# A change to a kernel

A Trainium2 kernel in raw Bass. Each change is traced through the code before it is run; then its result is given, and at the end why.

## The inputs

From the reference program:

~~~python
D_MODEL = 1024
BATCH = 1
SEQ = 128
DEPTH = 2
DEC_BATCH = 1
DEC_SEQ = 512
PAST_LEN = 128
GRID_W = 64
Q_BLOCK = 128
ROPE_THETA = 10000.0
DIFF_HEADS = 4
DIFF_HEAD_DIM = 64
DIFF_V_DIM = 2 * DIFF_HEAD_DIM
DIFF_QK_WIDTH = DIFF_HEADS * 2 * DIFF_HEAD_DIM
DIFF_WIDTH = DIFF_HEADS * DIFF_V_DIM
GQA_HEADS = 8
GQA_KV_HEADS = 2
GQA_HEAD_DIM = 64
GQA_GROUP = GQA_HEADS // GQA_KV_HEADS
GQA_WIDTH = GQA_HEADS * GQA_HEAD_DIM
GQA_KV_WIDTH = GQA_KV_HEADS * GQA_HEAD_DIM
FOURIER_GROUPS = 4
FOURIER_GROUP_DIM = 128
FOURIER_WIDTH = FOURIER_GROUPS * FOURIER_GROUP_DIM
N_BRANCH = 3
BRANCH_WIDTH = 512
IN_SIZES = (DIFF_QK_WIDTH, DIFF_QK_WIDTH, DIFF_WIDTH, GQA_WIDTH, GQA_KV_WIDTH, GQA_KV_WIDTH,
            FOURIER_WIDTH, N_BRANCH * D_MODEL)
IN_COLS = sum(IN_SIZES)
PEER_HEADS = 8
PEER_KEYS = 128
PEER_EXPERTS = PEER_KEYS * PEER_KEYS
PEER_QUERY_DIM = 128
PEER_HALF = PEER_QUERY_DIM // 2
PEER_TOPK = 16
PEER_CHUNK = 128
DEEPNORM_ALPHA = (2 * DEPTH) ** 0.25
def setup_inputs(seed: int = 0) -> dict:
    key = jax.random.key(seed)
    ks = jax.random.split(key, 24)
    def nrm(k, shape, scale):
        return jax.random.normal(k, shape, jnp.float32) * scale
    d = D_MODEL
    return {
        'x_prompt': nrm(ks[0], (BATCH, SEQ, d), 1.0),
        'x_sample': nrm(ks[1], (DEC_BATCH, DEC_SEQ, d), 1.0),
        'cache_diff_k': nrm(ks[2], (DEC_BATCH, DEPTH, PAST_LEN, DIFF_HEADS, 2 * DIFF_HEAD_DIM), 1.0),
        'cache_diff_v': nrm(ks[3], (DEC_BATCH, DEPTH, PAST_LEN, DIFF_HEADS, DIFF_V_DIM), 1.0),
        'cache_gqa_k': nrm(ks[4], (DEC_BATCH, DEPTH, PAST_LEN, GQA_KV_HEADS, GQA_HEAD_DIM), 1.0),
        'cache_gqa_v': nrm(ks[5], (DEC_BATCH, DEPTH, PAST_LEN, GQA_KV_HEADS, GQA_HEAD_DIM), 1.0),
        'c': nrm(ks[6], (DEC_BATCH, d), 1.0),
        'c_ctx': nrm(ks[7], (d,), 1.0),
        'w_mod': nrm(ks[8], (DEPTH, d, 6 * d), 0.5 * d ** -0.5),
        'b_mod': nrm(ks[9], (DEPTH, 6 * d), 0.01),
        'w_in': nrm(ks[10], (DEPTH, d, IN_COLS), d ** -0.5),
        'diff_lam': nrm(ks[11], (DEPTH, 4, DIFF_HEAD_DIM), 0.1),
        'diff_norm_g': 1.0 + nrm(ks[12], (DEPTH, DIFF_V_DIM), 0.01),
        'q_norm_g': 1.0 + nrm(ks[13], (DEPTH, GQA_HEAD_DIM), 0.01),
        'k_norm_g': 1.0 + nrm(ks[14], (DEPTH, GQA_HEAD_DIM), 0.01),
        'w_branch': nrm(ks[15], (DEPTH, N_BRANCH, BRANCH_WIDTH, d), DEEPNORM_BETA * BRANCH_WIDTH ** -0.5),
        'w_out': nrm(ks[16], (DEPTH, d, d), DEEPNORM_BETA * d ** -0.5),
        'ln_g': 1.0 + nrm(ks[17], (DEPTH, 2, d), 0.01),
        'ln_b': nrm(ks[18], (DEPTH, 2, d), 0.01),
        'peer_wq': nrm(ks[19], (DEPTH, d, PEER_HEADS * PEER_QUERY_DIM), d ** -0.5),
        'peer_subkeys': nrm(ks[20], (DEPTH, PEER_HEADS, 2, PEER_KEYS, PEER_HALF), PEER_HALF ** -0.5),
        'peer_u': nrm(ks[21], (DEPTH, PEER_EXPERTS, d), d ** -0.5),
        'peer_v': nrm(ks[22], (DEPTH, PEER_EXPERTS, d), DEEPNORM_BETA),
    }
def setup_inputs(seed=0):
    import zlib
    import numpy as np
    out = dict(_drawn_inputs(seed))
    spreads = {}
    factors = {'cache_diff_k': 7.599,
     'cache_diff_v': 7.265,
     'cache_gqa_k': 8.0,
     'cache_gqa_v': 8.0,
     'b_mod': 3.993,
     'diff_lam': 8.0,
     'diff_norm_g': 8.0,
     'q_norm_g': 8.0,
     'k_norm_g': 5.68}
    for name, (base, spread) in spreads.items():
        noise = np.random.default_rng([zlib.crc32(name.encode()), seed]).standard_normal(out[name].shape)
        drawn = base * np.exp(spread * noise) if base else spread * noise
        out[name] = __import__('jax').numpy.asarray(drawn.astype(out[name].dtype))
    for name, factor in factors.items():
        out[name] = (out[name] * factor).astype(out[name].dtype)
    return out
~~~

## The kernel

This version passes the check below. Parts that the changes do not touch are left out, as marked.

~~~python
from contextlib import ExitStack
from dataclasses import dataclass
import concourse.bass as bass
from concourse import mybir
from concourse.alu_op_type import AluOpType as ALU
F32 = mybir.dt.float32
F32R = mybir.dt.float32r
U32 = mybir.dt.uint32
BF16 = mybir.dt.bfloat16
ACT = mybir.ActivationFunctionType
AX = mybir.AxisListType
P = 128
D = 1024
KC = D // P
LAYERS = 2
NT = 5
T = NT * P
TILES = ((0, 1, 2), (3, 4))
# ... lines 19 to 33 left out
COLUMNS_AFTER = {2: 2, 5: 3, 8: 4, 10: 5}
# ... lines 35 to 55 left out
N_MOD = 24
N_COL = 6
N_HT = 15
N_HTV = 5
N_XT = 20
# ... lines 61 to 71 left out
N_MG = 48
# ... lines 73 to 84 left out
N_QUAD = ND * QUADS
CODE = 32
# ... lines 87 to 93 stand in the diff
assert all((i + 1) * (j + 1) > TOPK or any(a <= i < a + n and j < w for a, n, w in RECTANGLES)
           for i in range(TOPK) for j in range(TOPK))
# ... lines 96 to 98 left out
PER_TURN = 16
# ... lines 100 to 107 stand in the diff
    pairs: object
    whole: object
# ... lines 110 to 124 left out
def layer_at(l, per_layer, n):
    return l * per_layer + n
def trunk(nc, weights, u_rows, v_rows, consts, match_in, x_in, cond, bcol, rows, lnrows, cache_k, cache_v, x_wait,
          y, new_dk, new_dv, new_gk, new_gv, gate_matrix, gate_splits, code_rows):
    ctx = ExitStack()
    with ctx:
        def sem(name):
            return ctx.enter_context(nc.semaphore(name))
        slab_floats = 53200
        slab_at = -(-nc.sbuf_base // 32) * 32
        ctx.enter_context(nc.sbuf_tensor("slab", [P, slab_floats], F32))
        def at(name, shape, offset, dt=F32):
            size = 1
            for s in shape:
                size *= s
            size = size // 2 if dt == BF16 else size
            assert offset + size <= slab_floats, (name, offset, size)
            t = nc.alloc_sbuf_tensor_at(name, [P] + list(shape), dt, offset=slab_at + 4 * offset)
            return t, offset + -(-size // 8) * 8
        o = 0
        const, o = at("const", [NCONST], o)
        row_at = o
        row, o = at("row", [512], o)
        sidx, _ = at("sidx", [NS, P], row_at, U32)
        sgate, _ = at("sgate", [NS, P], row_at + NS * P)
        bc, o = at("bc", [48], o)
        modc, o = at("modc", [48, 2], o)
# ... lines 152 to 154 left out
        mv, o = at("mv", [NT, 2], o)
        var, o = at("var", [64], o)
# ... lines 157 to 163 stand in the diff
        rneg, o = at("rneg", [2], o)
        steps_at = o
        steps, _ = at("steps", [TOPK, TOPK], steps_at, BF16)
# ... lines 167 to 171 left out
        hT, o = at("hT", [KC, T], o)
# ... lines 173 to 176 left out
        ring_lo, _ = at("ring_lo", [RING, SLOT], ring_at, F32R)
        hT_lo, _ = at("hT_lo", [KC, T], ht_at, F32R)
# ... lines 179 to 197 left out
        ckb, _ = at("ckb", [640], ck_at)
        tmp_at = ck_at + 1024
        o = tmp_at
        lamp, _ = at("lamp", [2, 64], tmp_at + 4096)
        xn, _ = at("xn", [NT, D], z_at)
        sq, _ = at("sq", [2560], tmp_at)
        ring_4, _ = at("ring_4", [SLOT], ck_at + SLOT)
        ring_4_lo, _ = at("ring_4_lo", [SLOT], ck_at + SLOT, F32R)
        rot, _ = at("rot", [4, 1024], tmp_at)
        in_hi = [at("in_hi0", [SLOT], f_at, F32R)[0],
                 at("in_hi1", [SLOT], tmp_at + 4224, F32R)[0]]
        acs, _ = at("acs", [2, 2, 512], tmp_at)
# ... lines 210 to 216 left out
        oall, _ = at("oall", [NT, 512], z_at)
        mT, t = of_group("mT", KC, k_at)
        sq_out, _ = at("sq_out", [2560], k_at + KC * COLS[0])
        brT, _ = of_group("brT", 8, q_at)
        diag, _ = at("diag", [2, KC, P], t)
        x_mix = x
# ... lines 223 to 225 left out
        mT_lo, _ = of_group("mT_lo", KC, k_at, F32R)
        brT_hi, _ = of_group("brT_hi", 8, q_at, F32R)
        fT_hi, _ = of_group("fT_hi", 4, f_at, F32R)
# ... lines 229 to 235 stand in the diff
        q2_at = o
        qT2, _ = at("qT2", [8, COLS[1]], o)
# ... lines 238 to 247 left out
        code, _ = at("code", [CODE, P], cand_at, BF16)
# ... lines 249 to 254 left out
        sif16, _ = at("sif16", [16, TOPK, TOPK], score_at, BF16)
        cand16, _ = at("cand16", [16, TOPK, TOPK], cand_at, BF16)
# ... lines 257 to 262 left out
        pif, _ = at("pif", [2, P], o, BF16)
# ... lines 264 to 270 left out
        qT2_a, _ = at("qT2_a", [8, COLS[0]], k_at)
        keys_a, _ = at("keys_a", [HEADS, P], f_at)
        work_a, _ = at("work_a", [16, P], q_at)
# ... lines 274 to 276 left out
        cand16_a, _ = at("cand16_a", [16, TOPK, TOPK], cand_a, BF16)
        small_a = cand_a + SLOT
        assert t <= small_a
        sif16_a, _ = at("sif16_a", [16, TOPK, TOPK], arena, BF16)
# ... lines 281 to 302 left out
        mixed, _ = at("mixed", [ND, D], got_at)
        lnr2, _ = at("lnr2", [2, D], half_at[0])
# ... lines 305 to 327 left out
        PS = ctx.enter_context(nc.psum_tensor("PS", [P, 8 * 512], F32))
        def bank(b, a=0, e=512):
            return PS[:, b * 512 + a:b * 512 + e]
# ... lines 331 to 342 left out
        slot_full = [sem(f"slot_full{i}") for i in range(RING + 1)]
# ... lines 344 to 349 stand in the diff
        kv_stored = sem("kv_stored")
# ... lines 351 to 353 left out
        mod_full = sem("mod_full")
# ... lines 355 to 361 stand in the diff
        row_ready = sem("row_ready")
# ... lines 363 to 365 left out
        xT_full = sem("xT_full")
        hT_ready = sem("hT_ready")
        hT_vector = sem("hT_vector")
# ... lines 369 to 378 left out
        lam_sum = sem("lam_sum")
        lam_exp = sem("lam_exp")
# ... lines 381 to 393 left out
        x_away = sem("x_away")
        x_back = [sem(f"x_back{t}") for t in range(NT)]
# ... lines 396 to 408 left out
        mg_full = sem("mg_full")
# ... lines 410 to 448 left out
        got_used = sem("got_used")
# ... lines 450 to 452 left out
        layer_done = sem("layer_done")
        y_stored = sem("y_stored")
# ... lines 455 to 463 left out
        for g in range(2):
            merges = []
            for n in range(6):
                done = 24 * g + 4 * n
# ... lines 468 to 493 left out
        def _(sp):
# ... lines 495 to 501 left out
            def load_hi(l, g):
                if g < 2:
                    sp.wait_ge(out_full, layer_at(l, N_OUT, out_step(0, g + 3)))
                else:
                    sp.wait_ge(mg_full, layer_at(l, N_MG, 24 + 2 * (g - 1)))
# ... lines 507 to 513 left out
            with sp.Fori(0, LAYERS) as l:
# ... lines 515 to 558 left out
                def store_gates(b0, b1, done):
                    sp.dma_start(gate_matrix.rearrange("b p (g n) -> p b g n", g=2 * ND)[:, b0:b1, 2 * ND - 1, :],
                                 stg[:, 1, b0:b1, :, :].rearrange("p b j t -> p b (j t)")).then_inc(done, 16)
# ... lines 562 to 602 left out
                for s in range(2 * NB - 3, 2 * NB):
# ... lines 604 to 608 left out
                    load(l, PEER + s)
                    if s < 2 * NB - 1:
# ... lines 611 to 633 stand in the diff
                    nc.gpsimd.tensor_tensor(ring_lo[:, p, :], ring[:, p, :], in_hi[k % 2][:, :].bitcast(F32),
                                            ALU.subtract).then_inc(in_lo_ready, 1)
                pool.wait_ge(blk_ready, layer_at(l, N_BLK, 2))
                pool.dma_start(one(new_gk).rearrange("o p n -> (o p) n"), zk[:, 0, :]).then_inc(kv_stored, 16)
                pool.wait_ge(z_ready, layer_at(l, N_Z, 5 * 9))
                pool.dma_start(one(new_dk).rearrange("o p n -> (o p) n"), z[:, 0, 0, :]).then_inc(kv_stored, 16)
                pool.dma_start(one(new_dv).rearrange("o p n -> (o p) n"), V[:, 0, 0:512]).then_inc(kv_stored, 16)
                pool.dma_start(one(new_gv).rearrange("o p n -> (o p) n"), V[:, 0, 512:640]).then_inc(kv_stored, 16)
# ... lines 642 to 648 left out
                pool.wait_ge(row_full, layer_at(l, 2, 2))
                pool.dma_start(lnr[:, :, :], lnrows[l * 2:l * 2 + 1].rearrange("o a n -> (o a n)")
# ... lines 651 to 656 stand in the diff
                    pool.wait_ge(sif_ready, layer_at(l, NT, t + 1))
                    nc.gpsimd.tensor_copy(sif16[:, :, :, :], sif[:, :, :].unsqueeze(3).broadcast_to([P, 16, TOPK, TOPK])
                                          ).then_inc(sif16_ready, 1)
                pool.wait_ge(g_stored[0], layer_at(l, 16 * ND, 16 * ND))
                def gather(phase, k):
# ... lines 662 to 666 left out
                    if n >= GB:
                        pool.wait_ge(got_used, layer_at(l, N_GATHER, n - GB + 1))
                    pool.indirect_dma_start(
                        out=got[n % GB], out_offset=None,
                        in_=u_rows[:, :] if phase % 2 == 0 else v_rows[:, :],
                        in_offset=bass.IndirectOffsetOnAxis(ap=sidx[:, phase // 2, k:k + 1], axis=0),
                    ).then_inc(got_full[n % GB], 16)
                for phase in range(PHASES):
                    if phase % 2 == 0:
# ... lines 676 to 682 stand in the diff
            pool.wait_ge(kv_stored, 64 * LAYERS)
        @block.tensor
        def _(pe):
            mm = nc.tensor.matmul
            def group(out, pairs):
                for n, (a, b) in enumerate(pairs):
                    last = mm(out, a, b, start=(n == 0), stop=(n == len(pairs) - 1))
                return last
            def turn(out, in_):
                return nc.tensor.transpose(out, in_, ident)
            def mod_product(slot_w, out):
                w = slot_w.rearrange("p (k n) -> p k n", k=KC)
                for c in range(KC):
# ... lines 696 to 708 stand in the diff
                    mm(out, a_hi, b_lo, start=False, stop=False)
                    return mm(out, a_lo, b_hi, start=False, stop=final)
# ... lines 711 to 728 stand in the diff
                        for h in range(2):
                            j = 10 * part + 2 * t + h
                            if part == 0 and t >= 2:
                                if h == 0:
                                    pe.wait_ge(hT_ready, layer_at(l, N_HT, t - 1))
                                else:
                                    pe.wait_ge(hT_vector, layer_at(l, N_HTV, t - 1))
                            for c in range(4):
# ... lines 737 to 746 stand in the diff
                                pe.wait_ge(modc_ready, layer_at(l, 4, n // 4))
                            modulation(MOD2_SLOT[n], bank(6 + n % 4 // 2, 256 * (n % 2), 256 * (n % 2) + 256))
                def project(k, turns=()):
# ... lines 750 to 752 left out
                    for t in range(NT):
# ... lines 754 to 758 left out
                        for c in range(KC):
# ... lines 760 to 765 stand in the diff
                            pe.wait_ge(blk_ready, layer_at(l, N_BLK, 2))
                            pe.wait_ge(params, layer_at(l, 16 * PARAM_DMAS, 16 * PARAM_DMAS))
# ... lines 768 to 808 left out
                def dft_channels(k):
# ... lines 810 to 813 left out
                    if k == 0:
                        pe.wait_ge(modc_ready, layer_at(l, 4, 4))
# ... lines 816 to 846 left out
                def turn_probs(g, m):
                    t, u = unit(g)
                    src = wd[:, g // 2 % 2, :] if u < 4 else prob[:, 1, m, :]
# ... lines 850 to 852 left out
                    if t == 0:
                        turn(bank(6, 0, P), src[:, 0:P]).then_inc(t_full, 1)
# ... lines 855 to 916 left out
                def merge(group, j):
# ... lines 918 to 933 left out
                    elif group and j < 6:
                        pe.wait_ge(mg_done, layer_at(l, N_MG, 24 + j - 3))
                    elif j >= 2:
                        pe.wait_ge(mg_done, layer_at(l, N_MG, 24 * group + j - 1))
# ... lines 938 to 944 left out
                    src = fT[group] if n == 2 else brT[group][:, 4 * n:4 * n + 4, :]
                    group_sum(y_part, wb[:, :, dc * P:dc * P + P], src).then_inc(mg_full, 1)
                def group_sum(out, a, b):
                    return group(out, [(a[:, c, :], b[:, c, :]) for c in range(4)])
                def project_out(grp):
                    pe.wait_ge(mg_done, layer_at(l, N_MG, 24 * grp + 23))
                    tiles = TILES[grp]
# ... lines 952 to 1015 left out
                for j in range(24):
                    merge(1, j)
                    if j == 3:
# ... lines 1019 to 1022 left out
                        pe.wait_ge(mg_done, layer_at(l, N_MG, 24 + 4))
# ... lines 1024 to 1144 left out
        def _(act):
            A = nc.scalar.activation
# ... lines 1147 to 1161 stand in the diff
                    A(std[:, n0:n], var[:, n0:n], ACT.Sqrt).then_inc(std_ready, 1)
                def modulate(part, tiles):
                    for t in tiles:
                        s = 0 if t == 0 else 1
                        for h in range(1 if part == 0 else 2):
                            j = 10 * part + 2 * t + h
                            act.wait_ge(xT_full, layer_at(l, N_XT, j + 1))
                            b = ln_bank(part, t, h)
                            for c in range(4):
                                k = 4 * h + c
                                q = 24 * part + k
                                last = A(hT[:, k, t * P:t * P + P], bank(b, c * P, c * P + P), ACT.Identity,
                                         bias=modc[:, q, s:s + 1], scale=modc[:, q + 8, s:s + 1])
                            last.then_inc(hT_ready, 1)
                def in_slot_hi(k):
                    if k < N_IN:
# ... lines 1178 to 1201 stand in the diff
                            qk_out(*args)
                        j = 5 * k + t
                        act.wait_ge(z_full, layer_at(l, N_Z, j + 1))
                        src = bank(j % 4, 0, 256)
                        if k < 2:
                            dst = z[:, 0, t, :].rearrange("p (c v d) -> p c v d", c=4, v=2)[:, :, k, :]
                            last = nc.scalar.copy(dst, src.rearrange("p (c d) -> p c d", c=4))
                        elif k == 2:
                            nc.scalar.copy(zk[:, t, :], src[:, 0:P])
                            last = nc.scalar.copy(V[:, t, 512:640], src[:, P:256])
                        else:
                            n = (k - 3) // 2
                            cols = slice(256 * ((k - 3) % 2), 256 * ((k - 3) % 2) + 256)
# ... lines 1215 to 1222 left out
                def qk_out(dst, n, scale=1.0):
                    j = tr[0]
                    act.wait_ge(tr_full, layer_at(l, N_TR, j + 1))
                    src = bank(4 + j % 2, 0, n * P)
                    if dst.ndim == 3:
                        src = src.rearrange("p (c n) -> p c n", c=n)
                    if scale == 1.0:
                        nc.scalar.copy(dst, src).then_inc(tr_ready, 1)
                    else:
                        nc.scalar.mul(dst, src, scale).then_inc(tr_ready, 1)
# ... lines 1233 to 1245 left out
                def dft_out1(k):
                    act.wait_ge(f1_full, layer_at(l, N_F, k + 1))
                    if k == 0:
                        nc.scalar.copy(acs[:, 0, :, :].rearrange("p a n -> p (a n)"), PS[:, 2048:3072]).then_inc(f1_ready, 1)
# ... lines 1250 to 1253 left out
                def dft_out2(k):
                    act.wait_ge(f2_full, layer_at(l, N_F, k + 1))
                    src = bank(6 + k % 2)
                    if k == 0:
                        nc.scalar.copy(fT[0][:, :, 0:P], src.rearrange("p (g n) -> p g n", g=4)).then_inc(f2_ready, 1)
                    else:
                        nc.scalar.copy(fT[0][:, k - 1, P:P + 1], src[:, 0:1])
                        nc.scalar.copy(fT[1][:, k - 1, 0:1], src[:, WAVES - 1:WAVES])
                        nc.scalar.copy(acs[:, k % 2, 1, 0:512 - WAVES], src[:, WAVES:512]).then_inc(f2_edges, 1)
# ... lines 1263 to 1313 left out
                def merged_hi(group, c):
                    act.wait_ge(mg_done, layer_at(l, N_MG, 24 * group + 16 + c + 1))
                    nc.scalar.copy(mT_hi[group][c], mT[group][:, c, :]).then_inc(mT_hi_ready, 1)
                def rows_out(w):
                    act.wait_ge(row_full, layer_at(l, 2, w + 1))
                    nc.scalar.copy((gate1, gate2)[w][:, :, :].rearrange("p s n -> p (s n)"),
                                   PS[:, 2048:4096]).then_inc(row_ready, 1)
                def sigmoids(group, j):
                    act.wait_ge(mg_full, layer_at(l, N_MG, 24 * group + j + 1))
                    if j >= 2:
                        act.wait_ge(mg_done, layer_at(l, N_MG, 24 * group + j - 1))
                    A(sg[:, j % 2, 0:COLS[group]], merge_banks(group, j)[1], ACT.Sigmoid).then_inc(sg_ready, 1)
                    if j % 2 and (group == 0 or j >= 21):
                        slot_hi(group, j // 2 + 2)
# ... lines 1328 to 1335 stand in the diff
                        slot_hi(group, g)
# ... lines 1337 to 1343 left out
                def expand_indices(t, b):
                    act.wait_ge(sif_ready, l * NT + t + 1)
                    nc.scalar.copy(b.sif16[:, :, :, :], b.sif[:, :, :].unsqueeze(3).broadcast_to([P, 16, TOPK, TOPK])
                                   ).then_inc(sif16_ready, 1)
                def exp_best(t, b):
                    act.wait_ge(best_ready, l * NT + t + 1)
                    A(b.pw[:, :, :], b.pv[:, :, :], ACT.Exp).then_inc(exp_ready, 1)
# ... lines 1351 to 1372 left out
                act.wait_ge(mod_ready, layer_at(l, 2, 2))
# ... lines 1374 to 1397 left out
                def late_out(j, k, b, cols):
                    act.wait_ge(q_full, layer_at(l, N_Q, j))
                    nc.scalar.copy(qT2[:, 2 * k:2 * k + 2, cols],
                                   bank(b).rearrange("p (h n) -> p h n", h=2)[:, :, cols]).then_inc(q_ready, 1)
# ... lines 1402 to 1439 left out
                for t in range(ND):
                    if t == ND - 1:
                        split_hi(0, 0)
                    for n in range(QUADS + 1):
# ... lines 1444 to 1451 left out
                        if t == 1 and n == 24:
                            act.wait_ge(sc_full, layer_at(l, NT, NT))
                            nc.scalar.copy(hT_hi[:, :, :], hT[:, :, D0:T]).then_inc(hhi_ready, 1)
# ... lines 1455 to 1459 left out
                def gelu(b, buf_wait=True):
                    for j in range(2):
# ... lines 1462 to 1464 left out
                        A(act_g[:, j, :], bank(j, 0, TD), ACT.Gelu).then_inc(gelu_ready, 1)
# ... lines 1466 to 1470 left out
                def picked_gelu(s):
                    act.wait_ge(picked_ready, layer_at(l, NS, s + 1))
                    A(weight[:, :], picked[:, :], ACT.Gelu).then_inc(picked_act, 1)
# ... lines 1474 to 1500 left out
        def _(dve):
            tt, ts_, copy = nc.vector.tensor_tensor, nc.vector.tensor_scalar, nc.vector.tensor_copy
            stt = nc.vector.scalar_tensor_tensor
            reduce = nc.vector.tensor_reduce
            nc.vector.memset(cnds[:, :, :], 0.0).then_inc(cond_clear, 1)
            for _ in range(2):
# ... lines 1507 to 1519 stand in the diff
                    for t in tiles:
                        for h in range(2):
                            nc.vector.bn_stats(stats[:, t, h, :], src[:, t, 512 * h:512 * h + 512])
                    aggregate(tiles if all_of is None else all_of)
                def aggregate(tiles=range(NT)):
                    a, e = tiles[0], tiles[-1] + 1
                    dve.drain()
                    for t in tiles:
                        nc.vector.bn_aggr(mv[:, t, :], stats[:, t, :, :].rearrange("p a b -> p (a b)"))
                    dve.drain()
                    ts_(var[:, a:e], mv[:, a:e, 1], EPS, None, ALU.add).then_inc(var_ready, 1)
                def inverse_root(k, tiles=range(NT)):
                    a, e = tiles[0], tiles[-1] + 1
# ... lines 1533 to 1535 left out
                def h_low(t):
                    ts = slice(t * P, t * P + P)
                    dve.wait_ge(h_hi_ready, layer_at(l, NT, t + 1))
# ... lines 1539 to 1555 stand in the diff
                dve.drain()
                reduce(lamw[:, 0:2], lamp[:, :, :], AX.X, ALU.add).then_inc(lam_sum, 1)
                dve.wait_ge(lam_exp, l + 1)
                tt(lamw[:, 4:5], lamw[:, 2:3], lamw[:, 3:4], ALU.subtract)
                copy(lamw[:, 6:7], const[:, bass.ds(l * 2 + (C_LAM + 1), 1)])
                dve.drain()
# ... lines 1562 to 1585 stand in the diff
                    c = ropec.unsqueeze(2).broadcast_to([P, 4, heads, 32])
                    s = ropes.unsqueeze(2).broadcast_to([P, 4, heads, 32])
# ... lines 1588 to 1592 left out
                    dve.drain()
                    tt(xe, r[0], r[1], ALU.subtract)
# ... lines 1595 to 1607 stand in the diff
                    tmp = sq[:, 0:64 * n].rearrange("p (n d) -> p n d", d=64)
                    tt(tmp, v, v, ALU.mult)
                    dve.drain()
                    reduce(var[:, n0:n0 + n], tmp, AX.X, ALU.add)
                    dve.drain()
                ts_(var[:, 0:50], var[:, 0:50], 1.0 / 64, EPS, ALU.mult, ALU.add).then_inc(var_ready, 1)
# ... lines 1614 to 1616 left out
                for v, n0, n, g0 in ((gq, 0, 40, 256), (gk, 40, 10, 320)):
                    tt(v, v, rstd[:, n0:n0 + n].unsqueeze(2).broadcast_to([P, n, 64]), ALU.mult)
# ... lines 1619 to 1624 left out
                for buf, done in ((1, 25), (0, 35)):
# ... lines 1626 to 1628 left out
                    dve.wait_ge(z_ready, layer_at(l, N_Z, done))
# ... lines 1630 to 1632 left out
                def waves_out(k):
# ... lines 1634 to 1636 left out
                    tt(fT[1][:, k - 1, 1:2 * P], even[:, ::-1], odd[:, ::-1], ALU.add).then_inc(f2_ready, 1)
# ... lines 1638 to 1644 left out
                def maxima(g):
# ... lines 1646 to 1649 left out
                    reduce(nbias[:, g % 2, :], s, AX.X, ALU.min).then_inc(mx_ready, 1)
                def weights_of(g):
# ... lines 1652 to 1656 left out
                    if g % 2:
                        for m in range(2):
                            ts_(prob[:, 1, m, 0:w], prob[:, 1, m, 0:w], rinv[:, q, m:m + 1], None, ALU.mult).then_inc(w_ready, 1)
# ... lines 1660 to 1665 left out
                    stt(wd[:, b, 0:w], prob[:, 0, 1, 0:w], rneg[:, b:b + 1], prob[:, 0, 0, 0:w],
                        ALU.mult, ALU.add).then_inc(w_ready, 1)
# ... lines 1668 to 1690 left out
                ts_(modc[:, 32:40, :], modc[:, 32:40, :], 1.0, None, ALU.add).then_inc(mod_ready, 1)
# ... lines 1692 to 1703 left out
                def gated(group, j):
                    size = COLS[group]
                    dve.wait_ge(sg_ready, layer_at(l, N_MG, 24 * group + j + 1))
# ... lines 1707 to 1711 left out
                    else:
                        tt(mtmp[:, 0:size], y_part, s, ALU.mult)
                        dve.drain()
                        tt(m, m, mtmp[:, 0:size], ALU.add).then_inc(mg_done, 1)
# ... lines 1716 to 1720 left out
                def mixed_in(group, j):
                    tiles = TILES[group]
                    k, t = j // len(tiles), tiles[0] + j % len(tiles)
                    s = 0 if t == 0 else 1
                    cols = slice(256 * k, 256 * k + 256)
                    if k == 0:
                        dve.wait_ge(x_back[t], 16 * (l + 1))
# ... lines 1728 to 1730 left out
                    stt(x_mix[:, t, cols], x_mix[:, t, cols], ALPHA, otmp[:, j % 2, :], ALU.mult, ALU.add).then_inc(out_done, 1)
# ... lines 1732 to 1750 left out
                ts_(var[:, 0:20], var[:, 0:20], 1.0 / P, EPS, ALU.mult, ALU.add).then_inc(var_ready, 1)
# ... lines 1752 to 1883 left out
                def listed(t):
# ... lines 1885 to 1887 left out
                    tt(sidx[:, t, :], idx_a[:, 0, :], idx_a[:, 1, :], ALU.add).then_inc(sidx_ready, 1)
# ... lines 1889 to 1985 left out
                tt(hT_lo[:, :, D0:T], hT[:, :, D0:T], hT_hi[:, :, :].bitcast(F32), ALU.subtract).then_inc(hlo_ready, 1)
# ... lines 1987 to 1991 left out
                def weigh(b, u, turn):
                    dve.drain()
                    dve.wait_ge(g_loaded[u], 16 * (l * (NB // 2) + turn + 1))
# ... lines 1995 to 2001 left out
                def rows_of(phase, turn, c):
# ... lines 2003 to 2005 left out
                    dve.wait_ge(got_full[c % GB], 16 * (l * (N_GATHER // GB) + turn * (PER_TURN // GB) + (c // GB + 1)))
                    b3 = got[c % GB].rearrange("p (c n) -> p c n", c=KC)
                    if phase % 2 == 0:
                        hs = hT[:, :, s * P:s * P + P]
                        stt(b3, b3, 1.0, hs, ALU.mult, ALU.mult,
                            accum_out=pick16[:, c:c + 1]).then_inc(got_used, 1)
                    else:
                        stt(sums[c % 4], b3, weight16[:, c:c + 1], sums[c % 4], ALU.mult, ALU.add).then_inc(got_used, 1)
# ... lines 2014 to 2058 left out
                for phase in range(PHASES):
# ... lines 2060 to 2071 left out
                    else:
                        if phase == PHASES - 1:
                            dve.wait_ge(v_full, layer_at(l, NB, NB - 1))
                            nc.vector.memset(lamw[:, 10:11], 0.0).then_inc(ring_free, 1)
                        mix_row(phase // 2)
                dve.wait_ge(v_full, layer_at(l, NB, NB))
                nc.vector.memset(lamw[:, 12:13], 0.0).then_inc(ring_free, 1)
# ... lines 2079 to 2083 left out
                for t in range(ND):
                    stt(x[:, NS + t, :], x[:, NS + t, :], ALPHA, mixed[:, t, :], ALU.mult, ALU.add)
                dve.drain()
                for t in range(NS, NT):
                    for h in range(2):
                        nc.vector.bn_stats(stats[:, t, h, :], x[:, t, 512 * h:512 * h + 512])
# ... lines 2090 to 2098 stand in the diff
    ang = 2 * np.pi * ((n[:, None] * n[None, :]) % P) / P
    cos, sin = np.cos(ang) / np.sqrt(f(P)), np.sin(ang) / np.sqrt(f(P))
    tok = np.arange(4 * P)
    freq = np.float32(10000.0) ** (-np.arange(16, dtype=np.float32) / np.float32(16))
    pos = np.concatenate([(tok // 64)[:, None] * freq, (tok % 64)[:, None] * freq], -1).astype(np.float32)
    rc = np.cos(pos.astype(f)).reshape(4, P, 32).transpose(1, 0, 2).reshape(P, P)
    rs = np.sin(pos.astype(f)).reshape(4, P, 32).transpose(1, 0, 2).reshape(P, P)
    lam = []
    for layer in range(LAYERS):
# ... lines 2108 to 2116 stand in the diff
    ang = 2 * np.pi * ((m[:, None] * m[None, :]) % (4 * P)) / (4 * P)
    waves = np.concatenate([np.cos(ang[:, 0:WAVES]), np.sin(ang[:, 1:WAVES - 1])], 1) / np.sqrt(f(4 * P))
    dft = waves.astype(np.float32).reshape(4, P, 4 * P).transpose(1, 0, 2).reshape(P, SLOT)
    bit = (n[:, None] >> np.arange(7)) & 1
    value = 2.0 * (2 * bit - 1) * 0.5 ** np.arange(7)
    own = 1.0 - 2 * bit.sum(1)
    match = np.zeros((4, CODE, 2, 4, P), np.float32)
# ... lines 2124 to 2145 left out
        for group in range(2):
# ... lines 2147 to 2167 left out
def build(nc):
# ... lines 2169 to 2179 left out
    x_wait = dram("x_wait", (LAYERS, NT, P, D), "Internal")
    gate_splits = dram("gate_splits", (2 * N_SPLITS, P, SLOT), "Internal")
    code_rows = dram("code_rows", (P // 4, P, P // 2), "Internal")
    trunk(nc, **ins, **outs, gate_matrix=gate_matrix, x_wait=x_wait, gate_splits=gate_splits, code_rows=code_rows)
def layouts(np, i):
    c = np.ascontiguousarray
    table, dft, match = constants(np)
    rows = np.concatenate([i["diff_lam"].reshape(LAYERS, 256), i["q_norm_g"], i["k_norm_g"], i["diff_norm_g"]], 1)
# ... lines 2188 to 2217 left out
~~~

## The check

Each version is built for the chip and then run in the instruction-level simulator with its race detector on. The run must end, and the outputs must be finite and agree with the reference within bounds. A version can fail by a data race, a semaphore race, a deadlock, NaN or inf, wrong values, a read of memory that it has not written, or a refusal by the build. The simulator fills memory that was never written with NaN and refuses most reads of bytes that still belong to an earlier tile.

## Change 1, to the kernel above

~~~diff
--- before.py
+++ after.py
@@ -87,7 +87,7 @@
 CODE_AT = (2, 1, 3)
 BEST_AFTER = (17, 17)
 N_SPLIT = 2 * NB
-PARAM_DMAS = 4
+PARAM_DMAS = 3
 EXPERTS = KEYS * KEYS
 RECTANGLES = ((0, 1, 16), (1, 2, 8), (3, 4, 4), (7, 9, 2))
 PAIRS = sum(n * w for _, n, w in RECTANGLES)
@@ -100,8 +100,8 @@
 TURNS = P // PER_TURN
 N_GATHER = PHASES * P
 EARLY = 8
-C_ID, C_IOTA, C_COS, C_SIN, C_NSIN, C_ROPEC, C_ROPES, C_ONE, C_LAM, C_BASE, C_SEL = 0, 128, 256, 384, 512, 640, 768, 896, 1024, 1028, 1030
-NCONST = 1032
+C_ID, C_IOTA, C_COS, C_SIN, C_NSIN, C_ROPEC, C_ROPES, C_ONE, C_LAM, C_BASE = 0, 128, 256, 384, 512, 640, 768, 896, 1024, 1028
+NCONST = 1030
 @dataclass
 class Picked:
     work: object
@@ -157,7 +157,6 @@
         std, o = at("std", [64], o)
         rstd, o = at("rstd", [64], o)
         lamw, o = at("lamw", [16], o)
-        modp, o = at("modp", [16, 2], o)
         nbias, o = at("nbias", [2, 2], o)
         rsum, o = at("rsum", [2, 2], o)
         rinv, o = at("rinv", [4, 2], o)
@@ -229,7 +228,7 @@
         mT_hi = [[h[g][:, c, :] for h in (brT_hi, fT_hi) for c in range(4)] for g in range(2)]
         gate1, _ = at("gate1", [2, D], tmp_at + 3840)
         mrow, _ = at("mrow", [1024], slab_floats - 1024)
-        mrow_first, _ = at("mrow_first", [1024], slab_floats - 1024)
+        mrow_first = [mrow, at("mrow_first1", [1024], tmp_at)[0]]
         o = arena
         stg, o = at("stg", [2, NB, 2, 64], o)
         xn2, _ = at("xn2", [ND, D], arena)
@@ -344,6 +343,7 @@
         setup = sem("setup")
         ring_free = sem("ring_free")
         layer_free = sem("layer_free")
+        bc_in = sem("bc_in")
         params = sem("params")
         ln1_rows = sem("ln1_rows")
         ln2_rows = sem("ln2_rows")
@@ -355,7 +355,6 @@
         mrow_ready = sem("mrow_ready")
         col_full = sem("col_full")
         mod_ready = sem("mod_ready")
-        col_kept = sem("col_kept")
         modc_ready = sem("modc_ready")
         diag_ready = sem("diag_ready")
         row_full = sem("row_full")
@@ -611,23 +610,25 @@
                         b = s - (2 * NB - 3) + NB - 2
                         sp.wait_ge(weighed, layer_at(l, NB, b - 1))
                         load_g(b, b % 2)
-            sp.wait_ge(layer_done, LAYERS)
-            sp.dma_start(y.rearrange("t p d -> p t d"), x[:, :, :]).then_inc(y_stored, 16)
-            sp.wait_ge(y_stored, 16)
+            for t in range(NT):
+                sp.wait_ge(layer_done, t + 1)
+                sp.dma_start(y[t], x[:, t, :]).then_inc(y_stored, 16)
+            sp.wait_ge(y_stored, 16 * NT)
         @block.gpsimd
         def _(pool):
             pool.dma_start(cnd[:, :, :], cond.rearrange("p (k s) -> p k s", s=2)).then_inc(cond_in, 16)
-            pool.dma_start(x[:, :, :], x_in.rearrange("t p d -> p t d")).then_inc(setup, 16)
+            pool.dma_start(x[:, :, :], x_in.rearrange("t p d -> p t d")).then_inc(x_away, 16 * NT)
             pool.dma_start(const[:, :], consts).then_inc(setup, 16)
             for l in range(LAYERS):
                 def one(ap):
                     return ap[l:l + 1]
-                pool.wait_ge(layer_free, l + 1)
-                pool.dma_start(bc[:, :], one(bcol).rearrange("o p n -> (o p) n")).then_inc(params, 16)
+                pool.dma_start(bc[:, :], one(bcol).rearrange("o p n -> (o p) n")).then_inc(bc_in, 16)
                 pool.dma_start(row[:, :], one(rows).rearrange("o n -> (o n)").partition_broadcast(P)).then_inc(params, 16)
                 pool.dma_start(ckb[:, :], one(cache_k).rearrange("o p n -> (o p) n")).then_inc(params, 16)
                 pool.dma_start(V[:, 5, :], one(cache_v).rearrange("o p n -> (o p) n")).then_inc(params, 16)
-                pool.dma_start(one(x_wait).rearrange("o t p d -> p (o t) d"), x[:, :, :]).then_inc(x_away, 16)
+                for t in range(NT if l else 0):
+                    pool.wait_ge(layer_free, NT * (l - 1) + t + 1)
+                    pool.dma_start(x_wait[l, t], x[:, t, :]).then_inc(x_away, 16)
                 for k in range(N_IN):
                     p = POSITION[IN_SLOT[k]]
                     pool.wait_ge(in_hi_ready, layer_at(l, N_IN, k + 1))
@@ -651,6 +652,10 @@
                                .partition_broadcast(P)).then_inc(ln1_rows, 16)
                 for g in range(10, 12):
                     slot_lo(g)
+                for group in range(2):
+                    pool.wait_ge(mg_full, layer_at(l, N_MG, 24 * group + 24))
+                    for t in TILES[group]:
+                        pool.dma_start(x_mix[:, t, :], x_wait[l, t] if l else x_in[t]).then_inc(x_back[t], 16)
                 pool.wait_ge(out_full, layer_at(l, N_OUT, N_OUT))
                 pool.dma_start(match[:, :, :].rearrange("p a k -> p (a k)").bitcast(F32), match_in).then_inc(table_full, 16)
                 for t in range(NS + 1, NT):
@@ -676,7 +681,6 @@
                         pool.wait_ge(sidx_ready, layer_at(l, NS, phase // 2 + 1))
                     for k in range(P):
                         gather(phase, k)
-                pool.wait_ge(setup, 32)
                 pool.wait_ge(v_full, layer_at(l, NB, NB))
                 pool.dma_start(lnr2[:, :, :], lnrows[l * 2 + 1:l * 2 + 2].rearrange("o a n -> (o a n)")
                                .partition_broadcast(P)).then_inc(ln2_rows, 16)
@@ -696,13 +700,8 @@
                     g = c % 4
                     last = mm(out[32 * g:32 * g + 32, :], cnds[:, c, :], w[:, c, :], start=(c < 4), stop=(c >= 4))
                 last.then_inc(mod_full, 1)
-            def selected_columns(n, src, out):
-                pe.wait_ge(mrow_ready, n)
-                for k in range(8):
-                    last = mm(out[:, 2 * k:2 * k + 2], src[:, k * P:k * P + P], const[:, C_SEL:C_SEL + 2],
-                              start=True, stop=True)
-                last.then_inc(col_full, 1)
             pe.wait_ge(cond_ready, 1)
+            pe.wait_ge(setup, 16)
             with pe.Fori(0, LAYERS) as l:
                 def three(out, a_hi, a_lo, b_hi, b_lo, first, final):
                     mm(out, a_hi, b_hi, start=first, stop=False)
@@ -711,18 +710,17 @@
                 def modulation(slot, out):
                     wait_slot(pe, l, slot)
                     mod_product(slot_at(slot), out)
-                def mod_columns(n):
+                def mod_columns(n, rows, b):
                     pe.wait_ge(mrow_ready, n)
                     for k in range(8):
-                        last = turn(bank(6 + k // 4, k % 4 * P, k % 4 * P + P), mrow[:, k * P:k * P + P])
+                        last = turn(bank(b + k // 4, k % 4 * P, k % 4 * P + P), rows[:, k * P:k * P + P])
                     last.then_inc(col_full, 1)
                 for k in range(FIRST_MODS):
                     if k == 4:
                         pe.wait_ge(acc_taken, l + 1)
                     modulation(k, PS[:, 256 * k:256 * k + 256])
-                for n in range(2):
-                    selected_columns(layer_at(l, N_COL, n + 1), mrow_first, bank(0, 16 * n, 16 * n + 16))
-                pe.wait_ge(col_kept, l + 1)
+                    if k in (5, 7):
+                        mod_columns(layer_at(l, N_COL, k // 7 + 1), mrow_first[k // 7], 2 * (k // 7))
                 def ln_turn(part, src, tiles, first=0):
                     for t in tiles:
                         pe.wait_ge(xn_ready, layer_at(l, 10, 5 * part + t + 1))
@@ -737,10 +735,10 @@
                                 last = turn(bank(ln_bank(part, t, h), c * P, c * P + P),
                                             src[:, t - first, (4 * h + c) * P:(4 * h + c + 1) * P])
                             last.then_inc(xT_full, 1)
-                ln_turn(0, xn, range(NT))
+                ln_turn(0, xn, range(3))
                 def modulations(k):
                     if k in COLUMNS_AFTER:
-                        mod_columns(layer_at(l, N_COL, COLUMNS_AFTER[k] + 1))
+                        mod_columns(layer_at(l, N_COL, COLUMNS_AFTER[k] + 1), mrow, 6)
                     for n in range(16):
                         if IN_SLOT[k] < MOD2_SLOT[n] <= IN_SLOT[k] + MODS_AFTER[k]:
                             if n % 4 == 0 and n:
@@ -760,6 +758,8 @@
                             last = three(bank(j % 4, 0, 256), of_tile(h_hi, t)[:, c, :], hT_lo[:, c, t * P:t * P + P],
                                          w_hi[:, c, :], w_lo[:, c, :], c == 0, c == KC - 1)
                         last.then_inc(z_full, 1)
+                        if k == 0 and t < 2:
+                            ln_turn(0, xn, [t + 3])
                         if turns and t == 0:
                             pe.wait_ge(blk_ready, layer_at(l, N_BLK, {5: 1, 7: 3, 9: 4}[k]))
                         if turns and k == 5 and t == 3:
@@ -1147,15 +1147,11 @@
             act.wait_ge(cond_in, 16)
             act.wait_ge(cond_clear, 1)
             A(cnds[:, :, 0:2], cnd[:, :, :], ACT.Silu).then_inc(cond_ready, 1)
-            act.wait_ge(setup, 32)
             def mod_rows(slots, n, dst, src):
                 act.wait_ge(mod_full, slots)
                 if n is not None:
                     act.wait_ge(col_full, n)
                 nc.scalar.copy(dst, src).then_inc(mrow_ready, 1)
-            def keep_columns(n, b):
-                act.wait_ge(col_full, n)
-                nc.scalar.copy(modp[:, :, :].rearrange("p q s -> p (q s)"), bank(b, 0, 32)).then_inc(col_kept, 1)
             with act.Fori(0, LAYERS) as l:
                 def root(k, n, n0=0):
                     act.wait_ge(var_ready, layer_at(l, N_STD, k + 1))
@@ -1178,24 +1174,23 @@
                         wait_slot(act, l, IN_SLOT[k])
                         nc.scalar.copy(in_hi[k % 2][:, :], ring[:, POSITION[IN_SLOT[k]], :]).then_inc(in_hi_ready, 1)
                 act.wait_ge(acc_taken, l + 1)
-                mod_rows(layer_at(l, N_MOD, 4), None, mrow_first[:, :], PS[:, 0:1024])
+                for n in range(2):
+                    mod_rows(layer_at(l, N_MOD, 4 * n + 4), None, mrow_first[n][:, :], PS[:, 1024 * n:1024 * n + 1024])
                 root(0, NT)
-                mod_rows(layer_at(l, N_MOD, 8), layer_at(l, N_COL, 1), mrow_first[:, :], PS[:, 1024:2048])
-                keep_columns(layer_at(l, N_COL, 2), 0)
                 in_slot_hi(0)
-                act.wait_ge(lam_sum, l + 1)
-                A(lamw[:, 2:4], lamw[:, 0:2], ACT.Exp).then_inc(lam_exp, 1)
                 act.wait_ge(mod_ready, layer_at(l, 2, 1))
                 for t in range(NT):
                     modulate(0, [t])
                     act.drain()
                     if t == 0:
-                        act.wait_ge(x_away, 16 * (l + 1))
+                        act.wait_ge(x_away, layer_at(l, 16 * NT, 16 * NT))
                         act.wait_ge(xn_ready, layer_at(l, 10, NT))
                     act.wait_ge(hT_vector, layer_at(l, N_HTV, t + 1))
                     nc.scalar.copy(of_tile(h_hi, t), hT[:, :, t * P:t * P + P]).then_inc(h_hi_ready, 1)
                     if t == 2:
                         in_slot_hi(1)
+                act.wait_ge(lam_sum, l + 1)
+                A(lamw[:, 2:4], lamw[:, 0:2], ACT.Exp).then_inc(lam_exp, 1)
                 def project(k, turns=()):
                     for t in range(NT):
                         for args in turns[t] if turns else ():
@@ -1328,8 +1323,6 @@
                     if j >= 17:
                         merged_hi(group, j - 17)
                 def restore(group):
-                    for t in TILES[group]:
-                        act.dma_start(x_mix[:, t, :], x_wait[bass.ds(l, 1), t].rearrange("o p d -> p (o d)")).then_inc(x_back[t], 16)
                     merged_hi(group, 7)
                     for g in (14, 15):
                         act.wait_ge(out_full, layer_at(l, N_OUT, out_step(group, g - 13)))
@@ -1507,13 +1500,12 @@
                 nc.vector.memset(lamw[:, 10:11], 0.0).then_inc(ring_free, 1)
                 dve.drain()
             nc.vector.memset(lamw[:, 10:11], 0.0).then_inc(acc_taken, 1)
-            dve.wait_ge(setup, 32)
+            dve.wait_ge(setup, 16)
             for j in range(7):
                 nc.vector.memset(masks[:, j:j + 1], 1 << j)
             copy(steps[:, :, :], iota[:, 0:TOPK].unsqueeze(2).broadcast_to([P, TOPK, TOPK]))
-            copy(lamw[:, 8:10], const[:, 0:2]).then_inc(layer_free, 1)
-            dve.drain()
-            with dve.Fori(0, LAYERS) as l:
+            dve.wait_ge(x_away, 16 * NT)
+            for l in range(LAYERS):
                 def root_wait(k):
                     dve.wait_ge(std_ready, layer_at(l, N_STD, k + 1))
                 def statistics(src, tiles=range(NT), all_of=None):
@@ -1539,17 +1531,47 @@
                     tt(hT_lo[:, :, ts], hT[:, :, ts], of_tile(h_hi, t).bitcast(F32), ALU.subtract).then_inc(h_lo_ready, 1)
                 def normalise(t, dst):
                     return ts_(dst, x[:, t, :], mv[:, t, 0:1], rstd[:, t:t + 1], ALU.subtract, ALU.mult)
-                def post_norm(src, rows_sb, tiles):
+                def post_norm(src, rows_sb, tiles, done=None):
                     for t in tiles:
                         stt(x[:, t, :], src[:, t, :], mv[:, t, 0:1], rows_sb[:, 0, :], ALU.subtract, ALU.mult)
                     dve.drain()
                     for t in tiles:
                         last = stt(x[:, t, :], x[:, t, :], rstd[:, t:t + 1], rows_sb[:, 1, :], ALU.mult, ALU.add)
-                    return last
+                        if done is not None:
+                            last.then_inc(done, 1)
+                def mod_add(n):
+                    dve.wait_ge(col_full, layer_at(l, N_COL, n + 1))
+                    at_bank = 2 * n if n < 2 else 6
+                    parts = PS[:, 512 * at_bank:512 * at_bank + 1024].rearrange("p (q g r) -> p q r g", q=8, g=4)[:, :, 0:2, :]
+                    cols, more = modc[:, 8 * n:8 * n + 8, :], bc[:, 8 * n:8 * n + 8].unsqueeze(2).broadcast_to([P, 8, 2])
+                    reduce(cols, parts, AX.X, ALU.add)
+                    dve.drain()
+                    if n == 1:
+                        stt(cols, cols, 1.0, more, ALU.add, ALU.add).then_inc(mod_ready, 1)
+                    else:
+                        last = tt(cols, cols, more, ALU.add)
+                        if n:
+                            last.then_inc(modc_ready, 1)
                 statistics(x)
                 inverse_root(0)
                 for t in range(NT):
                     normalise(t, xn[:, t, :]).then_inc(xn_ready, 1)
+                dve.wait_ge(bc_in, 16 * (l + 1))
+                for n in range(2):
+                    mod_add(n)
+                dve.drain()
+                for t in range(NT):
+                    dve.wait_ge(xT_full, layer_at(l, N_XT, 2 * t + 2))
+                    for c in range(4):
+                        k = 4 + c
+                        s = 0 if t == 0 else 1
+                        last = ts_(hT[:, k, t * P:t * P + P], bank(4 + (2 * t + 1) % 4, c * P, c * P + P),
+                                   modc[:, k + 8, s:s + 1], modc[:, k, s:s + 1], ALU.mult, ALU.add)
+                    last.then_inc(hT_vector, 1)
+                    dve.drain()
+                    if t:
+                        h_low(t - 1)
+                h_low(NT - 1)
                 dve.wait_ge(params, layer_at(l, 16 * PARAM_DMAS, 16 * PARAM_DMAS))
                 lv = row[:, 0:256].rearrange("p (a b d) -> p a b d", a=2, b=2)
                 tt(lamp[:, :, :], lv[:, :, 0, :], lv[:, :, 1, :], ALU.mult)
@@ -1562,24 +1584,6 @@
                 tt(lamw[:, 4:5], lamw[:, 4:5], const[:, bass.ds(l * 2 + C_LAM, 1)], ALU.add)
                 dve.drain()
                 ts_(lamw[:, 5:6], lamw[:, 4:5], -1.0, None, ALU.mult)
-                dve.wait_ge(col_kept, l + 1)
-                cols = modp
-                tt(modc[:, 0:8, :], cols[:, 0:8, :], bc[:, 0:8].unsqueeze(2).broadcast_to([P, 8, 2]), ALU.add)
-                stt(modc[:, 8:16, :], cols[:, 8:16, :], 1.0, bc[:, 8:16].unsqueeze(2).broadcast_to([P, 8, 2]),
-                    ALU.add, ALU.add).then_inc(mod_ready, 1)
-                dve.drain()
-                for t in range(NT):
-                    dve.wait_ge(xT_full, layer_at(l, N_XT, 2 * t + 2))
-                    for c in range(4):
-                        k = 4 + c
-                        s = 0 if t == 0 else 1
-                        last = ts_(hT[:, k, t * P:t * P + P], bank(4 + (2 * t + 1) % 4, c * P, c * P + P),
-                                   modc[:, k + 8, s:s + 1], modc[:, k, s:s + 1], ALU.mult, ALU.add)
-                    last.then_inc(hT_vector, 1)
-                    dve.drain()
-                    if t:
-                        h_low(t - 1)
-                h_low(NT - 1)
                 def rotary(v, heads):
                     e = v.rearrange("p t h (f two) -> p t h f two", two=2)
                     xe, xo = e[:, :, :, :, 0], e[:, :, :, :, 1]
@@ -1595,13 +1599,6 @@
                     return tt(xo, r[2], r[3], ALU.add)
                 gq = z[:, 0, :, :].rearrange("p t (h d) -> p (t h) d", d=64)
                 gk = zk[:, :, :].rearrange("p t (h d) -> p (t h) d", d=64)
-                def mod_add(n):
-                    dve.wait_ge(col_full, layer_at(l, N_COL, n + 1))
-                    parts = PS[:, 3072:4096].rearrange("p (q g r) -> p q r g", q=8, g=4)[:, :, 0:2, :]
-                    reduce(modc[:, 8 * n:8 * n + 8, :], parts, AX.X, ALU.add)
-                    dve.drain()
-                    tt(modc[:, 8 * n:8 * n + 8, :], modc[:, 8 * n:8 * n + 8, :],
-                       bc[:, 8 * n:8 * n + 8].unsqueeze(2).broadcast_to([P, 8, 2]), ALU.add).then_inc(modc_ready, 1)
                 dve.wait_ge(z_ready, layer_at(l, N_Z, 15))
                 mod_add(2)
                 for v, n0, n in ((gq, 0, 40), (gk, 40, 10)):
@@ -2090,9 +2087,8 @@
                 aggregate()
                 inverse_root(13)
                 dve.wait_ge(ln2_rows, 16 * (l + 1))
-                post_norm(x, lnr2, range(NT)).then_inc(layer_done, 1)
+                post_norm(x, lnr2, range(NT), layer_done if l == LAYERS - 1 else layer_free)
                 dve.drain()
-                copy(lamw[:, 8:10], const[:, 0:2]).then_inc(layer_free, 1)
 def constants(np):
     f = np.float64
     n = np.arange(P)
@@ -2108,9 +2104,8 @@
         init = 0.8 - 0.6 * np.exp(-0.3 * layer)
         lam += [init, 1.0 - init]
     base = [layer * EXPERTS for layer in range(LAYERS)]
-    sel = np.eye(32)[:, 0:2]
     parts = [np.eye(P), np.tile(n, (P, 1)), cos, sin, -sin, rc, rs, np.ones((P, P)), np.tile(lam, (P, 1)),
-             np.tile(base, (P, 1)), np.tile(sel, (4, 1))]
+             np.tile(base, (P, 1))]
     table = np.concatenate(parts, 1).astype(np.float32)
     assert table.shape[1] == NCONST
     m = np.arange(4 * P)
~~~

### Trace

1. The diff, hunk by hunk.
- `PARAM_DMAS` goes from 4 to 3. `C_SEL` goes and `NCONST` becomes 1030.
- `modp` is removed. `mrow_first` becomes a list: `mrow` and a new buffer of 1024 floats at `tmp_at`.
- `bc_in` is added and `col_kept` removed.
- SP stores `y` tile by tile on `layer_done` t+1, and waits for `y_stored` 80.
- Pool: the x load increments `x_away` by 80, and `setup` counts only `const`. `bc`, `row`, `ckb` and `V[:, 5]` load without a `layer_free` wait. The `x_wait` stores are per tile and run in layer 1 only.
- Pool also takes over the `x_back` loads, gated by `mg_full`. Its `setup` 32 wait goes.
- PE: a `setup` 16 wait is added. `mod_columns` takes a source and a bank, and replaces `selected_columns`. `ln_turn` for tiles 3 and 4 moves into `project(0)`.
- ACT: the `setup` wait, `keep_columns` and the restore DMAs go, and the lambda exponential comes later.
- DVE: a Python loop replaces `Fori`. `mod_add` covers n = 0 and 1, the lambda work moves after `h_low`, and `post_norm` increments per tile.

2. Constants. The table parts end at `C_BASE` 1028 plus two columns, which is 1030 and meets `assert table.shape[1] == NCONST`. Only `row`, `ckb` and `V` now increment `params`: 48 per layer, the value of `layer_at(l, 16 * PARAM_DMAS, 16 * PARAM_DMAS)`.

3. `setup`. Only the const DMA raises it, to 16. PE has `pe.wait_ge(setup, 16)` before its first transpose with `ident`, and DVE waits for 16 before `copy(steps...)`. The printed waits for 32 on ACT, DVE and Pool are all gone, so none waits for an unreachable count.

4. `x_away`. The load adds 80; DVE waits for `16 * NT` = 80 before `statistics(x)`. In layer 1 five stores add 80, and ACT waits for `layer_at(1, 80, 80)` = 160. Is 80 legal for one DMA? The Trainium skill's DMA page has Pool add the excess when a completion increment is a larger multiple of 16, so the full value still stands for landed data. The layer-1 increments follow `layer_free`, which follows layer 0's use of ACT, so they cannot meet the wait for 80.

5. First modulations. For k = 0..3, banks 0 and 1 receive 256 columns each time; k = 4..7 fill banks 2 and 3. ACT waits for `mod_full` 4, copies banks 0 and 1 to `mrow`, then waits for 8 and copies banks 2 and 3 to the buffer at `tmp_at`.
At k = 5 PE waits for `mrow_ready` 1 (5 // 7 = 0) and transposes into banks 0 and 1. At k = 7 it waits for 2 and uses banks 2 and 3. Could PE wait on itself? The first copy needs k = 3 and the second needs modulation 7, which is issued before its columns. Each `mrow_ready` also shows that ACT has finished reading the banks about to be overwritten.

6. `mod_add`. For n = 0 `at_bank` is 0, for n = 1 it is 2, later 6. The slice of 1024 splits as 8·4·32, and two of the 32 rows are summed over g. This is the sum that the selector matrix formed. n = 1 adds the extra 1.0 as the removed `stt` did and increments `mod_ready`; n = 0 increments nothing, and n = 2..5 give `modc_ready` its four counts. `dve.wait_ge(bc_in, 16 * (l + 1))` precedes the first read of `bc`. One PSUM tensor enters each reduction, and the adds read SBUF, which is legal.
Does `project(0)` write banks 0 to 3 while DVE reads them? PE's operands include `hT_lo`, which DVE makes after `mod_add`; the exact wait is in lines left out.

7. The `ln_turn` rearrangement. PE does tiles 0, 1 and 2. DVE at t = 1 meets `xT_full` 4 and makes `h_low(0)`, so `project(0)` tile 0 can run if its omitted wait is per tile. Tile 3's transposes follow, waiting for `hT_ready` 2 and `hT_vector` 2. DVE at t = 2 gives `h_low(1)`; tile 1 is projected and tile 4 transposed. DVE t = 3 and 4 give lows 2 and 3, and the closing call gives 4.
The fifth projection reuses bank 0 and needs ACT's first output copy. ACT reaches that copy after `modulate(0, [4])`, whose transposes were issued after projection tile 1. No cycle appears. `xn` shares `z_at` with `z`, but ACT writes `z` only after `xT_full` for tile 4.

8. Lambda. DVE raises `lam_sum` after `h_low(NT - 1)`, and ACT waits for it after its loop of five `h_hi` copies. DVE's last `h_low` needs only the fifth `h_hi_ready`. `lamp` occupies 4096..4224 above `tmp_at`, and `in_hi[1]` begins at 4224: adjacent, disjoint.

9. The new buffer at `tmp_at`. It covers `tmp_at`..+1024. `ring_4` lies at `ck_at + SLOT`, which is `tmp_at + 1024` with SLOT = 2048 (the DFT's 4·512 row). They touch without overlap. `sq`, `acs` and `rot` share it later, after the columns have been taken. In layer 1 ACT may write it after `acc_taken` and `mod_full` 8 while DVE may still read `mixed` at `got_at` and `lnr2` at `half_at[0]`. Those offsets are not printed, so an overlap cannot be shown.

10. Early parameter loads in layer 1. The remaining guard is Pool's `v_full` wait. `row` shares bytes with `sidx` and `sgate`. `pool.wait_ge(got_used, ... n - GB + 1)` leaves up to GB gathers outstanding when the loads are issued. Do they still need their indices? The skill's DMA page has Pool's Q7 cores generate a SWDGE DMA's descriptors, and gathers and the load are issued on that one engine in order. That makes a late index read unlikely, though the skill does not state when an indirect DMA reads its offsets. `sgate` enters the weights that the earlier counted rows already used. `ckb` and `V` against `mixed` and `lnr2` depend on offsets left out.

11. x restore. Pool waits for `mg_full` 24, then 48; `mixed_in` waits for `x_back[t]` 16·(l + 1). Pool's earlier `slot_lo(10)` and `slot_lo(11)` need ACT's `slot_hi` at j = 17 and 19, before merge 23, so Pool arrives. Layer 0 reads `x_in`, the same values as the removed spill. Layer 1 reads `x_wait[1]`, ordered through `x_away` 160 on ACT and the later work.

12. Loop end. `layer_free` reaches 5 in layer 0, and Pool waits for 1..5. `layer_done` reaches 5 in layer 1, and SP waits for 1..5. Each increment sits on the final `stt` for its tile. `post_norm` no longer returns `last`; a caller in the omitted lines that chained on it would fail, but none is printed. `bass.ds` with an integer `l` is a plain fixed slice.

13. Weighing. The counts, banks and waits close on the printed lines. The riskiest access is the `row` load over `sidx`, closed only by issue on Pool after the gathers; next come the unprinted offsets at the layer boundary. A pass is forecast; a data race at that boundary is the main alternative.

Verdict before the run: it passes the check (chance of passing: 66 in 100).

### Result

The version failed with a data race.

~~~text
RaceCondition: Single-core race (core 0)
WRITE(row_50) without proper synchronization with prior op READ(sidx_51) that updates got_full4 to 1024, but this WRITE only waited on got_full4 >= 1008. The current op is SDMA packets on SWDGE queue 0 (qPoolDynamic) engines 0,1,2,3,4,5,6,7,8,9,10,11,12,13,14,15 (#532 on engine 0).
Prior Instruction I-3472 :  PL DMACopy out=[dt.float32@got_b_171_set:[[4096, 128], [1, 1024]]] in=[dt.float32@v_rows_set:[[1024, 32768], [1, 1024]], dt.uint32@sidx_51_set+252:[[256, 128], [1, 1]], R[Pool_last_index_3470]] queue=qPoolDynamic mode=Copy oob_is_err=True cce_op=AluOpType.bypass single_packet=False ant_dge_precooked=False  update:S[got_full4]+=16
Current Instruction I-3488 :  PL DMACopy out=[dt.float32@row_50_set:[[512, 128], [1, 512]]] in=[dt.float32@rows_set+512:[[0, 128], [1, 512]]] queue=qPoolDynamic mode=Copy oob_is_err=True cce_op=AluOpType.bypass single_packet=False ant_dge_precooked=False  update:S[params]+=16
~~~

## Trying a fix

The current op, I-3488, is layer 1's load of `row`. The prior op, I-3472, is a gather reading `sidx` at +252, that is tile 1, k = 124 of layer 0's last phase; it brings `got_full4` to 1024, while the load's order covers only 1008, one gather less. `sidx` starts at `row_at`. `gather` waits for `got_used` n - GB + 1, so no `got_used` wait covers the last GB gathers before the load, and issue on Pool does not order their reads. The change set this off by dropping `pool.wait_ge(layer_free, l + 1)`. The repair must put DVE's use of every gathered row before the load. The stores' waits, up to `layer_free` 5, do that. Moving `ckb` and `V` too would also cover any overlap with `mixed` and `lnr2`. `bc` has its own bytes and stays early.

~~~diff
--- before.py
+++ after.py
@@ -624,10 +624,10 @@
                     return ap[l:l + 1]
                 pool.dma_start(bc[:, :], one(bcol).rearrange("o p n -> (o p) n")).then_inc(bc_in, 16)
+                for t in range(NT if l else 0):
+                    pool.wait_ge(layer_free, NT * (l - 1) + t + 1)
+                    pool.dma_start(x_wait[l, t], x[:, t, :]).then_inc(x_away, 16)
                 pool.dma_start(row[:, :], one(rows).rearrange("o n -> (o n)").partition_broadcast(P)).then_inc(params, 16)
                 pool.dma_start(ckb[:, :], one(cache_k).rearrange("o p n -> (o p) n")).then_inc(params, 16)
                 pool.dma_start(V[:, 5, :], one(cache_v).rearrange("o p n -> (o p) n")).then_inc(params, 16)
-                for t in range(NT if l else 0):
-                    pool.wait_ge(layer_free, NT * (l - 1) + t + 1)
-                    pool.dma_start(x_wait[l, t], x[:, t, :]).then_inc(x_away, 16)
                 for k in range(N_IN):
                     p = POSITION[IN_SLOT[k]]
~~~

DVE raises `layer_free` to 5 only after its waits on `got_full` for all the gathers, so the three loads now follow every read of `sidx`, `mixed` and `lnr2`. No count or byte offset changes. No cycle is added: layer 0's last work needs nothing from these loads, and layer 1's DVE waits for `params` only after `h_low`. The remaining risk is a hidden fault in layer 1, chiefly ACT's early write at `tmp_at` while DVE may still read layer 0's last buffers. Chance of passing: 79 in 100.

The patched version passed the check.

The pass bears out that the check wants a later wait between the index reads and the load of `row`; the patched version was not run on a chip. It cures the fault but orders more than that: `row`, `ckb` and `V[:, 5]` now wait for `layer_free` 5, where a `got_used` wait for all of layer 0's gathers would cover `sidx`. The try says that the repair must put DVE's use of every gathered row first; that is more than `sidx` needs, since waits on the full `got_full` counts would cover its reads too. Their overlap with layer 0's end is given up. Moving `ckb` and `V` guessed at left-out offsets and was not tested alone.

## Why change 1 failed

The rule is the check's: a gather's read of its offsets ends with that gather's semaphore. The Trainium skill's page "DMA: Bandwidth & Descriptors" gives the completion semaphore as the ordering between DMAs, in place of a shared queue. Within one ring a later packet's write does come after an earlier packet's read, but the message names packets only for the load, not for the gather's read of `sidx`. Before the change, `pool.wait_ge(layer_free, l + 1)` held the loads until DVE's increment after `post_norm`, by when `rows_of` had waited for every gathered row. Harm on a chip is unclear.

The trace in hindsight. Step 10 found the place, the shared bytes and the outstanding gathers, then let issue order close it: "gathers and the load are issued on that one engine in order. That makes a late index read unlikely". It took the offsets as read at issue. The printed lines already pointed there: `sidx` at `row_at`, the removed `layer_free` wait, and a `got_used` wait that leaves GB gathers open.

Step 13 repeats the error, naming the `row` load riskiest yet "closed only by issue on Pool", which is not a close. The race that it kept as an alternative was the right outcome.

Step 4 holds: the patched version keeps the one load that raises `x_away` by 80, and it passed. Step 9's new buffer at `tmp_at` also stayed as it was and drew no message.

Step 10's remark that `sgate` was already used rests on the counted rows; the lines that read `sgate` are left out, and no message faulted it.

To carry over. When a change removes the wait before a write over bytes that earlier DMAs read, an index buffer included, check that the remaining waits follow the completion of every such DMA, here down to the last GB gathers; issue on the same Pool queue alone does not show it.
